# A change to a kernel

A Trainium2 kernel in raw Bass. Each change is traced through the code before it is run; then its result is given, and at the end why.

## The inputs

From the reference program:

~~~python
D_MODEL = 1024
BATCH = 1
SEQ = 256
DEPTH = 2
HEAD_DIM = 64
N_HEADS_A = 8
N_HEADS_B = 8
N_KV_B = 2
GQA_GROUP = N_HEADS_B // N_KV_B
DILATED_BRANCHES = ((128, 1), (512, 4), (2048, 16))
SWA_WINDOW = 128
BLK = 128
ROPE_THETA = 10000.0
D_FF = 3584
N_EXPERTS = 8
TOP_K = 2
RMS_EPS = 1e-5
WIDTH_A = N_HEADS_A * HEAD_DIM
WIDTH_B = N_HEADS_B * HEAD_DIM
KV_WIDTH_B = N_KV_B * HEAD_DIM
MIX_WIDTH = WIDTH_A + WIDTH_B
IN_SIZES = (WIDTH_A, WIDTH_A, WIDTH_A, WIDTH_B, KV_WIDTH_B, KV_WIDTH_B)
IN_WIDTH = sum(IN_SIZES)
IN_SPLITS = tuple(int(c) for c in np.cumsum(IN_SIZES)[:-1])
N_DENSE = (DEPTH + 1) // 2
N_MOE = DEPTH // 2
DEPTH_2 = 1
CTX_LEN = 256
GRID_W = 64
N_HEADS = 8
D_ATTN = N_HEADS * 2 * HEAD_DIM
D_HYENA = D_MODEL
SHORT_CONV = 3
FILTER_EMB = 33
FILTER_ORDER = 64
DECAY_TARGET = 1e-2
FAST_DECAY_PCT = 0.3
SLOW_DECAY_PCT = 1.5
D_FF_2 = 2816
Q_BLOCK = 128
N_MOD = 9
N_PROJ = 3 * D_HYENA + 3 * D_ATTN + 2 * D_MODEL
EPS = 1e-6
_drawn_inputs = setup_inputs
def setup_inputs(seed=0):
    out = dict(first_inputs(seed))
    for name, value in second_inputs(seed + 1).items():
        if name != "x":
            out[name + "_2"] = value
    return out
def setup_inputs(seed=0):
    import zlib
    import numpy as np
    out = dict(_drawn_inputs(seed))
    spreads = {}
    factors = {'mix_norm_a': 3.757,
     'mix_norm_b': 3.913,
     'sinks': 4.783,
     'ffn_norm': 3.191,
     'final_norm': 2.795,
     'b_ada_2': 3.733,
     'norm_g_2': 4.8,
     'hy_conv_b_2': 36.881,
     'filt_b1_2': 4.479,
     'filt_b2_2': 4.377,
     'filt_b3_2': 3.135,
     'filt_freq_2': 8.0,
     'lambda_k1_2': 24.632,
     'subln_g_2': 64.0,
     'lambda_q2_2': 3.835,
     'lambda_k2_2': 6.613}
    for name, (base, spread) in spreads.items():
        noise = np.random.default_rng([zlib.crc32(name.encode()), seed]).standard_normal(out[name].shape)
        drawn = base * np.exp(spread * noise) if base else spread * noise
        out[name] = jnp.asarray(drawn.astype(out[name].dtype))
    for name, factor in factors.items():
        out[name] = (out[name] * factor).astype(out[name].dtype)
    return out
~~~

## The kernel

This version passes the check below. Parts that the changes do not touch are left out, as marked.

~~~python
import math
from contextlib import ExitStack
import numpy as np
import concourse.bass as bass
from concourse import mybir
F32 = mybir.dt.float32
F32R = mybir.dt.float32r
I32 = mybir.dt.int32
U32 = mybir.dt.uint32
ALU = mybir.AluOpType
ACT = mybir.ActivationFunctionType
X = mybir.AxisListType.X
P = 128
SEQ = 256
D = 1024
KC = D // P
TILES = SEQ // P
HD = 64
THETA = 10000.0
FF = 3584
FF2 = 2816
NE = 8
QKV = 2304
BW = 512
FB = 256
NB1 = FF // FB
# ... lines 27 to 59 left out
    first = {k: v for k, v in parts.items()}
    parts = {}
    half = HD // 2
# ... lines 63 to 71 left out
    tt = t[:, None]
# ... lines 73 to 109 left out
def build(nc, t, out, AT1, N1, AT2, N2):
    ctx = ExitStack()
    with ctx:
# ... lines 113 to 118 left out
        with nc.sbuf_tensor("hTR", [P, KC, SEQ], F32R) as hTR:
            pass
        hT = sb("hT", [P, KC, SEQ])
        with nc.sbuf_tensor("hcTR", [P, KC, SEQ], F32R) as hcTR:
# ... lines 123 to 125 left out
        with nc.sbuf_tensor("ringL", [P, 2, KC, BW], F32R) as ringL:
            pass
        ringA = sb("ringA", [P, 2, KC, BW])
        with nc.sbuf_tensor("ringH", [P, 2, KC // 2, BW], F32R) as ringH:
            pass
        ringB = sb("ringB", [P, 2, FB // P, D])
# ... lines 132 to 142 left out
        sg = sb("sg", [P, 2, FB])
        hh = sb("hh", [P, 2, FB])
# ... lines 145 to 156 left out
        AR_N = 18688
        with nc.sbuf_tensor("arena", [P, AR_N], F32) as arena:
            pass
        with nc.sbuf_tensor("arenaR", [P, AR_N], F32R) as arenaR:
            pass
        with nc.sbuf_tensor("xs", [P, 2, KC, SEQ], F32R) as xs:
# ... lines 163 to 165 left out
        xgs = sb("xgs", [P, 2, KC, P], F32R)
        As = sb("As", [P, 2, 2, KC // 2, BW], F32R)
        Bs = sb("Bs", [P, FB // P, 2, D], F32R)
        hds = sb("hds", [P, 2, 2, FB // P, P], F32R)
        f32 = lambda v: v.bitcast(F32)
        def ar(off, *shape):
            n = int(np.prod(shape))
            assert off + n <= AR_N, (off, n)
            v = arena[:, off:off + n]
            if len(shape) == 1:
                return v
            if len(shape) == 2:
                return v.rearrange("p (a b) -> p a b", a=shape[0])
            return v.rearrange("p (a b c) -> p a b c", a=shape[0], b=shape[1])
        vec_row = arow[:, :, :].rearrange("p w n -> p (w n)")
        qkT = ar(0, 14, SEQ)
        S = [ar(3584, 4, 384), ar(5120, 4, 384)]
        PT = ar(6656, 4, 384)
# ... lines 184 to 189 stand in the diff
                return As[:, n % 2, h, :, :]
            if name[:3] == "out" and n == 0:
                return As[:, 1, h, :, :]
            return Bh[:, h, :, :] if n == 1 and name in ("out0", "out1", "wo") else ringH[:, h, :, :]
        xgT = ar(0, KC, P)
        ye = ar(1024, D)
        sel = ar(2048, TILES, P)
# ... lines 197 to 202 stand in the diff
        hs, hd, ha = ar(H0, TILES, D), ar(H0 + 2048, TILES, D), ar(H0 + 4096, TILES, D)
        flt = ar(H0 + 6144, 1024)
        decay = ar(H0 + 6144 + 1024, D)
        H0 -= D
        x0T, uT = ar(H0, KC, SEQ), ar(H0 + 2048, KC, SEQ)
        utok = ar(H0 + 4096, TILES, D)
# ... lines 209 to 234 left out
        ps = ctx.enter_context(nc.psum_tensor("ps", [P, 8, 512], F32))
# ... lines 236 to 241 left out
        ident = k1("ident")
# ... lines 243 to 246 left out
        A_full = [[sem(f"A_full{s}{h}") for h in range(2)] for s in range(2)]
        B_full = [sem(f"B_full{s}") for s in range(2)]
        A_lo_free = sem("A_lo_free")
        tile_done = sem("tile_done")
# ... lines 251 to 258 left out
        silu_done, h_ready, tp_done, hdT_ready, down_done, acc_free = (sem(n) for n in ("silu_done", "h_ready", "tp_done", "hdT_ready", "down_done", "acc_free"))
        A_high, A_split = sem("A_high"), sem("A_split")
        B_high, B_low = sem("B_high"), sem("B_low")
        hd_high = sem("hd_high")
        xs_high, xs_split, xr_high, xr_split, xg_high, xg_split = (sem(n) for n in ("xs_high", "xs_split", "xr_high", "xr_split", "xg_high", "xg_split"))
# ... lines 264 to 269 left out
        gathered, xg_ready, selg_tp, selgT_ready, mixed_back, added = (sem(n) for n in ("gathered", "xg_ready", "selg_tp", "selgT_ready", "mixed_back", "added"))
# ... lines 271 to 281 left out
        a, b, s, f, ja, jd, q, xc = 0, 0, 0, 0, 0, 0, 0, 0
        ph = {}
        A_LANDED, TILES_THROUGH, landed, through = [], [], [[0, 0], [0, 0]], 0
        SPLIT = {}
        def take(nb, loads, tiles):
            nonlocal a, through
            for _ in range(nb):
                landed[a % 2][0] += 16 * loads
                A_LANDED.append(landed[a % 2][0])
                through += tiles
                TILES_THROUGH.append(through)
                a += 1
        def proj(name, nb, tiles=2, by="both", split=False):
            nonlocal ja, jd, q
            ph[name] = dict(a=a, nb=nb, ja=ja, jd=jd, td=through, tiles=tiles, by=by, q=q, name=name)
            q += nb if split else 0
# ... lines 298 to 308 stand in the diff
            s += nb * TILES * times
            f += times
        def ada(name, n, row):
            ph[name] = dict(a=a, td=through, row=row, nb=n)
            for j in range(n):
                ADA[row + j] = a + j, through + j + 1
            take(n, 1, 1)
        ADA = {}
        proj("in0", 5, split=True)
        ada("ada0", 9, 0)
        proj("out0", 2, by="dve", split=True)
        ffn("dense", NB1)
        proj("in1", 5, split=True)
# ... lines 322 to 328 stand in the diff
        ph["z"] = dict(a=a, nb=6, td=through, q=q, name="z")
        q += 6
        take(6, 1, 4)
        proj("hyo", 2, split=True)
# ... lines 333 to 363 left out
        def pairs(eng, nb, first=0, straight=False):
            lo, hi = first // 2, nb // 2
# ... lines 366 to 377 left out
        def blocks(eng, nb, body, head=1):
            m = (nb - 1) // 2
            for i in range(head):
                body(i, 0, False)
                body(i, 1, False)
            with eng.Fori(head, m) as i:
                body(i, 0, False)
# ... lines 385 to 390 stand in the diff
            return ffn_count(p, T, e, i, u, tt, back) + (p["td"] - p["s"])
        def started(v):
            return not isinstance(v, int) or v > 0
        def emptied(p, i, u, tt):
            T = p["tiles"]
# ... lines 396 to 409 left out
        def _(sp):
            w2d = lambda ap: ap.rearrange("(k p) n -> p k n", p=P)
# ... lines 412 to 418 left out
            def load_A(a, n, w, width=BW, first=0):
                v = w2d(w)
                for h in range(2):
                    if a >= 2:
                        half_free(a, h)
                    sl = slice(4 * h, 4 * h + 4)
# ... lines 425 to 431 left out
            def load_ffn(p, wg, wu, wd, e=0, ring=None):
                nb = p["nb"]
                vd = wd.rearrange("(k p) n -> p k n", p=P)
                def A(n, i, u):
                    a0 = p["a"] + u
                    for h in range(2):
                        if isinstance(i, int) and i == 0 and a0 - 2 not in SPLIT:
                            half_free(a0, h)
                        else:
                            sp.wait_ge(A_split, e * (2 * nb) + i * 4 + (2 * (p["q"] + u) - 3 + h))
                        sl = slice(4 * h, 4 * h + 4)
                        sp.dma_start(ringA[:, a0 % 2, sl, 0:FB], w2d(wg)[:, sl, bass.ds(n * FB, FB)]).then_inc(A_full[a0 % 2][h], 16)
                        sp.dma_start(ringA[:, a0 % 2, sl, FB:BW], w2d(wu)[:, sl, bass.ds(n * FB, FB)]).then_inc(A_full[a0 % 2][h], 16)
                def B(n, i, u):
                    b0 = p["b"] + u
# ... lines 447 to 449 left out
                    sp.dma_start(ringB[:, b0 % 2, :, :], vd[:, bass.ds(n * 2, 2), :]).then_inc(B_full[b0 % 2], 16)
                A(0, 0, 0)
                A(1, 0, 1)
                if ring:
                    sp.wait_ge(*ring)
# ... lines 455 to 468 left out
                    B(nb - 1, m, 0)
                else:
                    B(nb - 1, m - 1, 1)
# ... lines 472 to 487 stand in the diff
                    if started(v):
                        sp.wait_ge(B_low, v)
                    sp.dma_start(ringB[:, b0 % 2, :, :], wd(e).rearrange("(k p) n -> p k n", p=P)[:, bass.ds(n * 2, 2), :]).then_inc(B_full[b0 % 2], 16)
# ... lines 491 to 520 left out
            for l in range(2):
                wi = t["w_in"][l * D:(l + 1) * D, :]
                p = ph[f"in{l}"]
                for n in range(5):
                    if l or n:
                        load_A(p["a"] + n, n, wi, FB if n == 4 else BW)
                    if l == 0 and n == 1:
                        sp.dma_start(fnrow[:, :], t["final_norm"].partition_broadcast(P)).then_inc(rows_in, 16)
                        sp.dma_start(sinkr[:, :, :].rearrange("p a b -> p (a b)"), t["sinks"].partition_broadcast(P)).then_inc(rows_in, 16)
                        sp.dma_start(rout[:, :, :], w2d(t["router"])).then_inc(rows_in, 16)
# ... lines 531 to 533 left out
                if l == 1:
                    load_ada(ph["adar"])
                if l == 0:
                    load_ffn(ph["dense"], t["dense_w_gate"], t["dense_w_up"], t["dense_w_down"])
            one = lambda w: lambda e: w[bass.ds(e, 1), :, :].rearrange("o k n -> (o k) n")
            load_experts(ph["moe"], one(t["moe_w_gate"]), one(t["moe_w_up"]), one(t["moe_w_down"]))
            g0 = t["w_ff_in_2"][0:D, 0:FF2], t["w_ff_in_2"][0:D, FF2:2 * FF2], t["w_ff_out_2"][0:FF2, :]
            load_ffn(ph["ff0c"], *g0)
            load_ffn(ph["ff0x"], *g0)
            kvc = lambda n: load_A(ph["kvc"]["a"] + n, n % 2, t["w_in_2"], first=(5 if n < 2 else 4) * D)
            kvc(0)
            kvc(1)
            sp.wait_ge(x_ready, XR["ff0x"])
            sp.dma_start(c2[:, :], t["const2"]).then_inc(c2_in, 16)
            sp.dma_start(flt[0:33, 0:64], t["filt_w1_2"]).then_inc(filt_in, 16)
# ... lines 549 to 576 left out
        def _(pe):
            mm = nc.tensor.matmul
            tr = nc.tensor.transpose
# ... lines 580 to 604 left out
                nb, T = p["nb"], p["tiles"]
# ... lines 606 to 629 left out
                nb, T = p["nb"], p["tiles"]
# ... lines 631 to 648 left out
            def feed(p, lhs, T, e=0, ready=None, xsm=None, after=None, head=1, leads=True, drains=True, rows=None, turns_free=None):
# ... lines 650 to 666 left out
                def gu(i, u, h):
                    a_ = e * (2 * nb) + i * 4 + (2 * (p["q"] + u) + h + 1)
                    for tt in range(T):
                        bank = tt if T == 2 else u
# ... lines 671 to 694 left out
                def down(i, u):
                    first = isinstance(i, int) and i == 0 and u == 0
                    for tt in range(T):
                        buf = tt if T == 2 else u
# ... lines 699 to 708 left out
                        m.then_inc(down_done, 2 // T)
                def body(i, u, last):
                    lead = leads and isinstance(i, int) and i == 0 and u == 0
                    prev = (i, 0) if u else (i - 1, 1)
                    if lead and rows:
                        gu_rows()
                        return
                    gu(i, u, 0)
                    if turns_free and isinstance(i, int):
                        turns_free(2 * i + u)
                    if not lead:
                        turn(*prev)
                    gu(i, u, 1)
                    if not lead:
                        down(*prev)
                    if after and isinstance(i, int):
                        after(2 * i + u)
                    if last and drains:
                        turn(i, u)
                        idle_products(4)
# ... lines 729 to 734 stand in the diff
                    pe.wait_ge(added, 2 * e - 2)
                for half in range(2):
                    for k in range(4):
                        for tt in range(TILES):
                            o = (4 * half + k) * P
                            last = mm(ps[:, 6 + half, k * P:(k + 1) * P], xn[:, tt, o:o + P], sel[:, tt, :], start=tt == 0, stop=tt == TILES - 1)
                    last.then_inc(gathered, 1)
            def scatter(e, tt):
                if tt == 0:
                    pe.wait_ge(selgT_ready, e + 1)
                    pe.wait_ge(acc_free, e + (moe["f"] + 1))
# ... lines 746 to 752 left out
            def expert(e):
                first, final = isinstance(e, int) and e == 0, isinstance(e, int) and e == NE - 1
                def after(n):
                    if n in (2, 3) and not first:
                        scatter(e - 1, n - 2)
                    if n == NB1 - 2:
                        pe.wait_ge(selg_ready, e + 1)
                        for tt in range(TILES):
                            last = tr(ps[:, 3, tt * P:(tt + 1) * P], selg[:, tt, :], ident)
# ... lines 762 to 768 stand in the diff
                if m in COL_OF:
                    if n:
                        pe.wait_ge(spread_copied, units_before(n))
                    both_rows = k1("pick").rearrange("p (w c) -> p w c", w=2)[:, :, 0]
                    for k in range(4):
                        last = mm(ps[:, bank, 2 * k:2 * k + 2], arow[:, n % 2, k * P:(k + 1) * P], both_rows, start=True, stop=True)
                    last.then_inc(spread, 1)
                else:
                    for q, (g, who) in enumerate(GATE_OF[m]):
                        pe.wait_ge(spread_copied, units_before(n) + q)
                        mm(ps[:, bank, :], k1("pick")[:, who * P:(who + 1) * P], arow[:, n % 2, :], start=True, stop=True).then_inc(spread, 1)
            def modulation(n, bank=1):
# ... lines 781 to 784 left out
                a0 = ADA[n][0]
                for k in range(KC):
                    if k % 4 == 0:
                        pe.wait_ge(A_full[a0 % 2][k // 4], A_LANDED[a0])
# ... lines 789 to 793 left out
            def heads(l):
                def head(h):
# ... lines 796 to 799 left out
                def turn_heads(c):
                    pe.wait_ge(rope_ready, 3 * l + (1 if c < 8 else 2 if c < 12 else 3))
                    before = c // 2 - 1 if c < 8 else 3 if c < 10 else c // 2
# ... lines 803 to 882 left out
            split_stream = lambda l, tt, k: xs[:, l, k, tt * P:(tt + 1) * P]
# ... lines 884 to 920 left out
            before, c0 = k1("before"), 2 * NE
# ... lines 922 to 929 left out
            with pe.If(pe.value_load(most[0:1, 0:1], min_val=0, max_val=SEQ) < CAP + 1):
# ... lines 931 to 933 left out
                    expert(e)
                expert(NE - 1)
                idle_products(3)
                for tt in range(TILES):
# ... lines 938 to 945 stand in the diff
                        turn_rows("ff0x", n - 1, hf)
            def x_rows_out(n):
                if n in (2, 3):
                    pe.wait_ge(pn_hi, PN["ff0x"]["hi"] + n - 1)
                    pe.wait_ge(pn_lo, PN["ff0x"]["lo"] + n - 1)
            feed(ph["ff0c"], split_stream, 2, ready=2 * ph["ff0c"]["xc"] + 1, xsm=xs_split, head=2, drains=False, after=x_rows, turns_free=x_rows_out)
            feed(ph["ff0x"], lambda l, tt, k: split_h[l][:, k, tt * P:(tt + 1) * P], 2, ready=2 * ph["ff0x"]["xc"] + 1, xsm=xs_split, leads=False)
            def context_tile(q):
                p, tt = ph["kvc"], q % 2
                a0 = p["a"] + q // 2
                if q >= 2:
                    pe.wait_ge(pj_act, p["ja"] + q - 1)
                for k in range(KC):
                    if tt == 0 and k % 4 == 0:
                        pe.wait_ge(A_full[a0 % 2][k // 4], A_LANDED[a0])
                    m = mm(ps[:, tt, :], hcT[:, k, tt * P:(tt + 1) * P], ringA[:, a0 % 2, k, :], start=k == 0, stop=k == KC - 1)
                    if tt == TILES - 1 and k == 3:
                        m.then_inc(A_lo_free, 1)
                m.then_inc(tile_done, 1)
# ... lines 965 to 1216 left out
        def _(act):
# ... lines 1218 to 1275 left out
                nb, T = p["nb"], p["tiles"]
# ... lines 1277 to 1279 left out
                        act.wait_ge(tile_done, i * (2 * T) + (u * T + tt + 1 + p["td"]))
                        A(dst(tt, n, cols), ps[:, bank(u, tt), 0:cols], func).then_inc(pj_act, 1)
            def A_parts(p, e, i, u, h, fresh=False):
                act.wait_ge(A_full[(p["a"] + u) % 2][h], e * (16 * p["nb"]) + i * 32 + A_LANDED[p["a"] + u])
                if fresh:
                    pass
                elif h == 0:
                    act.wait_ge(A_lo_free, e * p["nb"] + i * 2 + (p["a"] + u))
                else:
                    act.wait_ge(tile_done, e * (2 * p["nb"]) + i * 4 + TILES_THROUGH[p["a"] + u - 1])
                A(As[:, h, 0, :, :], ringA[:, (p["a"] + u) % 2, 4 * h:4 * h + 4, :], ACT.Copy).then_inc(A_high, 1)
# ... lines 1291 to 1298 left out
            def feed(p, T, e=0, ahead=False, head=1, leads=True, drains=True, before=None, split_rows=None):
# ... lines 1300 to 1307 left out
                def body(i, u, last):
                    if before and isinstance(i, int):
                        before(2 * i + u)
                    if not (leads and isinstance(i, int) and i == 0 and u == 0):
                        hidden(*((i, 0) if u else (i - 1, 1)))
                    nxt = (i + 1, 0) if u else (i, 1)
                    if not last or ahead:
                        A_parts(p, e, *nxt, 0)
                    if last and split_rows:
                        split_rows(0)
                    for tt in range(T):
                        act.wait_ge(tile_done, thru(p, T, e, i, u, tt))
                        v = ffn_count(p, T, e, i, u, tt, 3 - T)
                        if started(v):
                            act.wait_ge(h_ready, v)
                        A(sg[:, tt if T == 2 else u, :], ps[:, tt if T == 2 else u, 0:FB], ACT.Silu).then_inc(silu_done, 2 // T)
                    if not last or ahead:
                        A_parts(p, e, *nxt, 1)
                    if last and split_rows:
                        split_rows(1)
                    b0 = p["b"] + u
                    act.wait_ge(B_full[b0 % 2], e * (8 * nb) + i * 16 + 16 * (b0 // 2 + 1))
                    v = ffn_count(p, 2, e, i, u, 1, 1)
                    if started(v):
                        act.wait_ge(down_done, v)
                    A(Bs[:, :, 0, :], ringB[:, b0 % 2, :, :], ACT.Copy).then_inc(B_high, 1)
                    if last and drains:
                        hidden(i, u)
                blocks(act, nb, body, head)
            def spread_row(n, bank=1):
                m, half = n // 2, n % 2
                for q in range(UNITS[n]):
                    act.wait_ge(spread, units_before(n) + q + 1)
                    if m in COL_OF:
                        A(modT[:, COL_OF[m], 4 * half:4 * half + 4, :], ps[:, bank, 0:8].rearrange("p (k w) -> p k w", w=2), ACT.Copy).then_inc(spread_copied, 1)
                    else:
                        A(gateG[:, GATE_OF[m][q][0], half * BW:(half + 1) * BW], ps[:, bank, :], ACT.Copy).then_inc(spread_copied, 1)
            def modulation(n, bank=1):
                act.wait_ge(tile_done, ADA[n][1])
# ... lines 1347 to 1352 stand in the diff
            def keep_y(e):
                act.wait_ge(down_done, e * (2 * NB1) + (ph["moe"]["s"] + 2 * NB1))
                A(ye[:, :], ps[:, 4:6, :].rearrange("p a b -> p (a b)"), ACT.Copy).then_inc(acc_free, 1)
# ... lines 1356 to 1367 stand in the diff
            def rope_tables():
                act.wait_ge(vt_copied, 1)
                A(cT[:, :, 0:2].rearrange("p k w -> p w k"), vcol[:, 0, 96:112].rearrange("p (w k) -> p w k", w=2), ACT.Silu).then_inc(c_silu, 1)
                act.wait_ge(ang_ready, 1)
# ... lines 1372 to 1379 left out
            for l in range(2):
# ... lines 1381 to 1384 left out
                else:
                    act.wait_ge(tile_done, p["td"])
# ... lines 1387 to 1409 left out
                    act.wait_ge(tile_done, p["td"] + 2 * n + 1)
# ... lines 1411 to 1462 left out
                mix, ffn = f"mix{l}", f"ffn{l}"
# ... lines 1464 to 1481 left out
                nxt = ph["dense"] if l == 0 else ph["moe"]
# ... lines 1483 to 1512 left out
                    expert(e)
                expert(NE - 1)
            with act.Else():
# ... lines 1516 to 1523 stand in the diff
            for tt in range(TILES):
                tile_stats("ff0x", tt, x, [(x_ready, XR["final"])])
                tile_root(tt, tt + 1, D, 1e-6)
            def acc_squares(nm, *turned):
                act.wait_ge(*turned)
                act.wait_ge(down_done, ph[nm]["s"] + 2 * NB2)
                squares(lambda tt: ps[:, 4 + 2 * tt:6 + 2 * tt, :].rearrange("p a b -> p (a b)"), 1, 1e-6)
            def x_rows(n):
                if n in (2, 3):
                    tt = n - 2
                    scale, shift = mod_cols(0, 0)
                    act.wait_ge(pn_tp, PN["ff0x"]["tp"] + 2 * tt + 1)
# ... lines 1536 to 1538 left out
                if n == 3:
                    act.wait_ge(pn_hi, PN["ff0x"]["hi"] + 2)
                    act.wait_ge(pn_lo, PN["ff0x"]["lo"] + 2)
                    for h in range(2):
                        A(hcTR[:, 4 * h:4 * h + 4, :], hT[:, 4 * h:4 * h + 4, :], ACT.Copy).then_inc(xs_high, 1)
# ... lines 1544 to 1621 left out
                act.wait_ge(tile_done, p["td"] + 2 * n + 1)
# ... lines 1623 to 1656 left out
                    act.wait_ge(tile_done, p["td"] + tile + 1)
# ... lines 1658 to 1684 left out
                act.wait_ge(tile_done, p["td"] + tt + 1)
# ... lines 1686 to 1690 left out
                act.wait_ge(tile_done, p["td"] + 2 + tt + 1)
# ... lines 1692 to 1719 left out
        def _(dve):
# ... lines 1721 to 1777 left out
                nb, T = p["nb"], p["tiles"]
# ... lines 1779 to 1781 left out
                        dve.wait_ge(tile_done, n * T + tt + 1 + p["td"])
                        V.tensor_copy(dst(tt, n, cols), ps[:, bank(u, tt), 0:cols]).then_inc(pj_dve, 1)
            def add_out(p, n, tt):
                dve.wait_ge(tile_done, 2 * n + tt + 1 + p["td"])
# ... lines 1786 to 1794 left out
            def A_parts(p, e, i, u, h):
                dve.wait_ge(A_high, e * (2 * p["nb"]) + i * 4 + (2 * (p["q"] + u) + h + 1))
                V.tensor_tensor(As[:, h, 1, :, :], ringA[:, (p["a"] + u) % 2, 4 * h:4 * h + 4, :], f32(As[:, h, 0, :, :]), ALU.subtract).then_inc(A_split, 1)
# ... lines 1798 to 1800 left out
            def feed(p, T, e=0, ahead=False, head=1, leads=True, drains=True, after=None, split_rows=None, settles=True):
                nb = p["nb"]
                def hidden(i, u):
                    for tt in range(T):
                        buf = tt if T == 2 else u
                        dve.wait_ge(hd_high, ffn_count(p, T, e, i, u, tt))
                        flat = lambda v: v.rearrange("p a b -> p (a b)")
                        V.tensor_tensor(flat(hds[:, buf, 1, :, :]), ps[:, 2 + tt, 0:FB], f32(flat(hds[:, buf, 0, :, :])), ALU.subtract).then_inc(hdT_ready, 2 // T)
                def body(i, u, last):
                    if not (leads and isinstance(i, int) and i == 0 and u == 0):
                        hidden(*((i, 0) if u else (i - 1, 1)))
                    nxt = (i + 1, 0) if u else (i, 1)
                    if not last or ahead:
                        A_parts(p, e, *nxt, 0)
                    if last and split_rows:
                        split_rows(0)
                    for tt in range(T):
                        buf = tt if T == 2 else u
                        dve.wait_ge(silu_done, ffn_count(p, T, e, i, u, tt))
                        v = ffn_count(p, T, e, i, u, tt, 3 - T)
                        if started(v):
                            dve.wait_ge(tp_done, v)
                        V.tensor_tensor(hh[:, buf, :], sg[:, buf, :], ps[:, buf, FB:BW], ALU.mult).then_inc(h_ready, 2 // T)
                    if not last or ahead:
                        A_parts(p, e, *nxt, 1)
                    if last and split_rows:
                        split_rows(1)
                    dve.wait_ge(B_high, e * nb + i * 2 + (p["b"] + u + 1))
                    V.tensor_tensor(Bs[:, :, 1, :], ringB[:, (p["b"] + u) % 2, :, :], f32(Bs[:, :, 0, :]), ALU.subtract).then_inc(B_low, 1)
                    if after and isinstance(i, int):
                        after(2 * i + u)
                    if last and drains:
                        hidden(i, u)
# ... lines 1834 to 1839 stand in the diff
                flat = lambda v: v[:, bass.ds(e, 1), :].rearrange("p o t -> p (o t)")
                pcol, gcol = (small[:, 346:348], small[:, 348:350]) if gated else (small[:, 350:352], small[:, 352:354])
                V.tensor_copy(pcol, flat(slots))
                V.tensor_copy(gcol, flat(gates)).then_inc(col_ready, 1)
# ... lines 1844 to 1850 left out
            def dispatch(e):
                for half in range(2):
                    dve.wait_ge(gathered, 2 * e + (half + 1))
                    g = vcol[:, 0, 24 + 4 * half:28 + 4 * half].unsqueeze(2).broadcast_to([P, 4, P])
                    V.tensor_tensor(xgT[:, 4 * half:4 * half + 4, :], ps[:, 6 + half, :].rearrange("p (k s) -> p k s", k=4), g, ALU.mult).then_inc(xg_ready, 1)
# ... lines 1856 to 1859 left out
            def rows_part(e, h):
                dve.wait_ge(xg_high, 2 * e + (h + 1))
                V.tensor_tensor(xgs[:, 1, 4 * h:4 * h + 4, :], xgT[:, 4 * h:4 * h + 4, :], f32(xgs[:, 0, 4 * h:4 * h + 4, :]), ALU.subtract).then_inc(xg_split, 1)
            def expert(e):
                first, final = isinstance(e, int) and e == 0, isinstance(e, int) and e == NE - 1
                def after(n):
                    if n in (2, 3) and not first:
                        add(e - 1, n - 2)
                    if n == 3:
                        if not first:
                            dve.wait_ge(selg_tp, e)
                        one_hot(e, 2 * e + 2, True)
                        if not final:
                            dve.wait_ge(gathered, 2 * e + 2)
# ... lines 1874 to 1880 stand in the diff
                ch.done(V.reciprocal(rr[:, 0:2], std[:, 0:2]))
                for tt in range(TILES):
                    last = V.scalar_tensor_tensor(xn[:, tt, :], src(tt), rr[:, tt:tt + 1], gateG[:, g, :], ALU.mult, ALU.mult)
                if signal:
                    last.then_inc(acc_free, 1)
                    dve.wait_ge(acc_free, signal)
# ... lines 1887 to 1959 left out
                    dve.wait_ge(tile_done, p["td"] + 2 * n + 2)
# ... lines 1961 to 2111 left out
            with dve.If(dve.value_load(most[0:1, 0:1], min_val=0, max_val=SEQ) < CAP + 1):
# ... lines 2113 to 2118 left out
                    expert(e)
                expert(NE - 1)
                for tt in range(TILES):
                    add(NE - 1, tt)
# ... lines 2123 to 2129 stand in the diff
                    for tt in range(TILES):
                        last = V.scalar_tensor_tensor(x[:, tt, :], acc(tt), gcol[:, tt:tt + 1], x[:, tt, :], ALU.mult, ALU.add)
                    last.then_inc(acc_free, 1)
                x_parts(hT, 0, xr_high, xr_split)
# ... lines 2134 to 2136 left out
                dve.wait_ge(acc_free, 1 + NE)
            dve.sem_inc(x_ready, 1)
            x_parts(hcT, ph["ff0c"]["xc"])
            dve.wait_ge(nrm_std, SQ["final"])
# ... lines 2141 to 2144 left out
            dve.wait_ge(x_ready, XR["final"])
            for tt in range(TILES):
                tile_scale("ff0x", tt, x, tt + 1)
# ... lines 2148 to 2263 left out
                dve.wait_ge(tile_done, p["td"] + 2 * n + 2)
# ... lines 2265 to 2332 left out
                dve.wait_ge(tile_done, p["td"] + 2 * n + tt + 1)
# ... lines 2334 to 2417 left out
~~~

## The check

Each version is built for the chip and then run in the instruction-level simulator with its race detector on. The run must end, and the outputs must be finite and agree with the reference within bounds. A version can fail by a data race, a semaphore race, a deadlock, NaN or inf, wrong values, a read of memory that it has not written, or a refusal by the build. The simulator fills memory that was never written with NaN and refuses most reads of bytes that still belong to an earlier tile.

## Change 1, to the kernel above

~~~diff
--- before.py
+++ after.py
@@ -184,6 +184,7 @@
         qkv = ar(13072, TILES, QKV)
         kdup = ar(17680, TILES, 2 * P)
         O = qkv[:, :, 0:D]
+        BX = arenaR[:, 12288:16384].rearrange("p (q r n) -> p q r n", q=2, r=2)
         Bh = Bs[:, :, :, :].rearrange("p q r n -> p (q r n)").rearrange("p (h k n) -> p h k n", h=2, k=KC // 2)
         def high(name, n, h):
             if name[:2] == "in":
@@ -197,6 +198,7 @@
         selg = ar(2304, TILES, P)
         selgT = ar(2560, TILES, P)
         chosen = ar(2816, TILES, NE)
+        sgW, hhW = ar(3072, TILES, BW), ar(4096, TILES, BW)
         KF = ar(0, 5, D)
         c2 = ar(5120, N2)
         H0 = 5120 + N2
@@ -298,11 +300,11 @@
             take(nb, 1, tiles)
             ja += {"both": nb * tiles // 2, "act": nb * tiles}.get(by, 0)
             jd += {"both": nb * tiles // 2, "dve": nb * tiles}.get(by, 0)
-        def ffn(name, nb, times=1):
+        def ffn(name, nb, times=1, loads=2):
             nonlocal b, s, f, q, xc
             ph[name] = dict(a=a, b=b, s=s, f=f, nb=nb, td=through, q=q, xc=xc)
             SPLIT.update((a + n, q + n) for n in range(nb * times))
-            take(nb * times, 2, TILES)
+            take(nb * times, loads, TILES)
             q += nb * times
             xc += 1 if name in ("ff0c", "ff0x") else 0
             b += nb * times
@@ -322,7 +324,7 @@
         ada("ada1", 7, 9)
         proj("out1", 2, by="dve", split=True)
         ada("adar", 2, 16)
-        ffn("moe", NB1, NE)
+        ffn("moe", NB1, NE, loads=1)
         ffn("ff0c", NB2)
         ffn("ff0x", NB2)
         proj("kvc", 4, by="act")
@@ -385,6 +387,10 @@
                 body(i, 1, False)
             for n in range(2 * m, nb):
                 body(m, n % 2, n == nb - 1)
+        def unit_landed(p, e, i, u):
+            if isinstance(e, int) and isinstance(i, int):
+                return A_LANDED[p["a"] + e * p["nb"] + 2 * i + u]
+            return e * (8 * p["nb"]) + i * 16 + A_LANDED[p["a"] + u]
         def ffn_count(p, T, e, i, u, tt, back=0):
             return e * (2 * p["nb"]) + i * 4 + (2 * u + (tt + 1) * (2 // T) - 2 * back + p["s"])
         def thru(p, T, e, i, u, tt, back=0):
@@ -472,16 +478,14 @@
             def load_experts(p, wg, wu, wd):
                 nb = p["nb"]
                 def A(e, i, u):
-                    n, a0 = i * 2 + u, p["a"] + u
-                    g, up = wg(e), wu(e)
+                    a0 = p["a"] + u
                     for h in range(2):
                         if isinstance(e, int) and isinstance(i, int) and i == 0:
                             half_free(a0, h)
                         else:
                             sp.wait_ge(A_split, e * (2 * nb) + i * 4 + (2 * (p["q"] + u) - 3 + h))
                         sl = slice(4 * h, 4 * h + 4)
-                        sp.dma_start(ringA[:, a0 % 2, sl, 0:FB], w2d(g)[:, sl, bass.ds(n * FB, FB)]).then_inc(A_full[a0 % 2][h], 16)
-                        sp.dma_start(ringA[:, a0 % 2, sl, FB:BW], w2d(up)[:, sl, bass.ds(n * FB, FB)]).then_inc(A_full[a0 % 2][h], 16)
+                        sp.dma_start(ringA[:, a0 % 2, sl, :], w2d((wg, wu)[u](e))[:, sl, bass.ds(i * BW, BW)]).then_inc(A_full[a0 % 2][h], 16)
                 def B(e, i, u):
                     n, b0 = i * 2 + u, p["b"] + u
                     v = e * nb + i * 2 + (b0 - 1)
@@ -729,6 +733,60 @@
                         down(i, u)
                 blocks(pe, nb, body, head)
             moe = ph["moe"]
+            def gate_or_up(e, i, u, h, T, lhs, ready, rows_split_):
+                for tt in range(T):
+                    bank = u if T == 1 else 2 * u + tt
+                    if h == 0:
+                        full, half = ffn_count(moe, 2, e, i - 1, 1, 1), ffn_count(moe, 2, e, i, 0, tt, 2)
+                        if T == 2 and u == 0 and started(half):
+                            pe.wait_ge(hdT_ready, half)
+                        if started(full):
+                            pe.wait_ge(h_ready if u else silu_done, full)
+                    if tt == 0:
+                        pe.wait_ge(A_split, e * (2 * NB1) + i * 4 + (2 * (moe["q"] + u) + h + 1))
+                        if isinstance(i, int) and i == 0 and u == 0:
+                            pe.wait_ge(rows_split_, ready + h)
+                    for k in range(4 * h, 4 * h + 4):
+                        for n, (l, r) in enumerate(((0, 0), (0, 1), (1, 0))):
+                            m = mm(ps[:, bank, :], lhs(l, tt, k), As[:, h, r, k % 4, :], start=k == 0 and n == 0, stop=k == KC - 1 and n == 2)
+                    if h == 1:
+                        m.then_inc(tile_done, 2 // T)
+                if h == 0:
+                    m.then_inc(A_lo_free, 1)
+            def turn_part(e, i, u, T, bank=2, follows=True):
+                for tt in range(T):
+                    pe.wait_ge(h_ready, ffn_count(moe, T, e, i, 1, tt))
+                    v = ffn_count(moe, T, e, i, u, tt, 1)
+                    if follows and started(v):
+                        pe.wait_ge(hdT_ready, v)
+                    for q in range(2):
+                        src = hh[:, u, q * P:(q + 1) * P] if T == 1 else hhW[:, tt, u * FB + q * P:u * FB + (q + 1) * P]
+                        m = tr(ps[:, bank if T == 1 else tt, q * P:(q + 1) * P], src, ident)
+                    m.then_inc(tp_done, 2 // T)
+            def down_part(e, i, u, T, weights=Bs, qs=range(2)):
+                first = isinstance(i, int) and i == 0 and u == 0
+                for tt in range(T):
+                    if first and tt == 0:
+                        pe.wait_ge(acc_free, e + moe["f"])
+                    pe.wait_ge(hdT_ready, ffn_count(moe, T, e, i, u, tt))
+                    if tt == 0:
+                        pe.wait_ge(B_low, e * NB1 + i * 2 + (moe["b"] + u + 1))
+                    for q in qs:
+                        for n, (l, r) in enumerate(((0, 0), (0, 1), (1, 0))):
+                            for half in range(2):
+                                m = mm(ps[:, 4 + 2 * tt + half, :], hds[:, u if T == 1 else tt, l, q, :], weights[:, q, r, half * 512:(half + 1) * 512],
+                                       start=first and q == 0 and n == 0, stop=q == 1 and n == 2, skip_group_check=True)
+                    if 1 in qs:
+                        m.then_inc(down_done, 2 // T)
+            def all_tokens(e):
+                def body(i, u, last):
+                    for h in range(2):
+                        gate_or_up(e, i, u, h, 2, split_stream, 1, xr_split)
+                    if u:
+                        for part in range(2):
+                            turn_part(e, i, part, 2)
+                            down_part(e, i, part, 2)
+                blocks(pe, NB1, body)
             def gather(e):
                 pe.wait_ge(sel_ready, e + 1)
                 if not isinstance(e, int) or e >= 2:
@@ -762,7 +820,25 @@
                         last.then_inc(selg_tp, 1)
                         if not final:
                             gather(e + 1)
-                feed(moe, lambda l, tt, k: xgs[:, l, k, :], 1, e, 2 * e + 1, xg_split, after, head=2, leads=first, drains=final)
+                def body(i, u, last):
+                    lead = first and isinstance(i, int) and i == 0
+                    gate_or_up(e, i, u, 0, 1, lambda l, tt, k: xgs[:, l, k, :], 2 * e + 1, xg_split)
+                    if not lead:
+                        turn_part(e, i - 1, u, 1)
+                    gate_or_up(e, i, u, 1, 1, lambda l, tt, k: xgs[:, l, k, :], 2 * e + 1, xg_split)
+                    if last and final:
+                        down_part(e, i - 1, u, 1, qs=(0,))
+                        turn_part(e, i, 0, 1)
+                        pe.wait_ge(selgT_ready, e + 1)
+                        turn_part(e, i, 1, 1, 3, False)
+                        down_part(e, i - 1, u, 1, qs=(1,))
+                        down_part(e, i, 0, 1, BX)
+                        down_part(e, i, 1, 1)
+                    elif not lead:
+                        down_part(e, i - 1, u, 1)
+                    if isinstance(i, int):
+                        after(2 * i + u)
+                blocks(pe, NB1, body, 2)
             def spread_row(n, bank=1):
                 m, half = n // 2, n % 2
                 pe.wait_ge(row_copied, n + 1)
@@ -938,8 +1014,8 @@
                     scatter(NE - 1, tt)
             with pe.Else():
                 with pe.Fori(0, NE - 1) as e:
-                    feed(moe, split_stream, 2, e, 1, xr_split)
-                feed(moe, split_stream, 2, NE - 1, 1, xr_split)
+                    all_tokens(e)
+                all_tokens(NE - 1)
             def x_rows(n):
                 if n in (1, 2):
                     for hf in range(2):
@@ -1347,6 +1423,51 @@
                 if n >= 2:
                     act.wait_ge(spread, units_before(n - 1))
                 A(arow[:, n % 2, :], ps[:, bank, :], ACT.Copy).then_inc(row_copied, 1)
+            def unit_high(e, i, u, h):
+                p = ph["moe"]
+                act.wait_ge(A_full[(p["a"] + u) % 2][h], unit_landed(p, e, i, u))
+                if h == 0:
+                    act.wait_ge(A_lo_free, e * NB1 + i * 2 + (p["a"] + u))
+                else:
+                    act.wait_ge(tile_done, e * (2 * NB1) + i * 4 + TILES_THROUGH[p["a"] + u - 1])
+                A(As[:, h, 0, :, :], ringA[:, (p["a"] + u) % 2, 4 * h:4 * h + 4, :], ACT.Copy).then_inc(A_high, 1)
+            def part_high(e, i, u, T, bank=2):
+                p = ph["moe"]
+                for tt in range(T):
+                    act.wait_ge(tp_done, ffn_count(p, T, e, i, u, tt))
+                    v = ffn_count(p, T, e, i, u, tt, 3 - T)
+                    if started(v):
+                        act.wait_ge(down_done, v)
+                    A(hds[:, u if T == 1 else tt, 0, :, :].rearrange("p a b -> p (a b)"), ps[:, bank if T == 1 else tt, 0:FB], ACT.Copy).then_inc(hd_high, 2 // T)
+            def gate_silu(e, i, T):
+                p = ph["moe"]
+                for tt in range(T):
+                    act.wait_ge(tile_done, thru(p, T, e, i, 0, tt))
+                    v = ffn_count(p, 2, e, i - 1, 1, 1)
+                    if started(v):
+                        act.wait_ge(h_ready, v)
+                    A(sg[:, :, :].rearrange("p u n -> p (u n)") if T == 1 else sgW[:, tt, :], ps[:, tt, :], ACT.Silu).then_inc(silu_done, 4 // T)
+            def down_high(e, i, u, dst=Bs, back=1):
+                p = ph["moe"]
+                b0 = p["b"] + u
+                act.wait_ge(B_full[b0 % 2], e * (8 * NB1) + i * 16 + 16 * (b0 // 2 + 1))
+                v = ffn_count(p, 2, e, i, u, 1, back)
+                if back and started(v):
+                    act.wait_ge(down_done, v)
+                A(dst[:, :, 0, :], ringB[:, b0 % 2, :, :], ACT.Copy).then_inc(B_high, 1)
+            def all_tokens(e):
+                def body(i, u, last):
+                    nxt = (i + 1, 0) if u else (i, 1)
+                    for h in range(2):
+                        unit_high(e, *nxt, h)
+                    if u == 0:
+                        gate_silu(e, i, 2)
+                        down_high(e, i, 0)
+                    else:
+                        part_high(e, i, 0, 2)
+                        down_high(e, i, 1)
+                        part_high(e, i, 1, 2)
+                blocks(act, NB1, body)
             def rows_part(e, h):
                 act.wait_ge(xg_ready, 2 * e + (h + 1))
                 A(xgs[:, 0, 4 * h:4 * h + 4, :], xgT[:, 4 * h:4 * h + 4, :], ACT.Copy).then_inc(xg_high, 1)
@@ -1356,12 +1477,36 @@
             def expert(e):
                 first, final = isinstance(e, int) and e == 0, isinstance(e, int) and e == NE - 1
                 def before(n):
-                    if n == 1 and not first:
+                    if n == 2 and not first:
                         keep_y(e - 1)
                     if n == NB1 - 1:
                         act.wait_ge(selg_tp, e + 1)
                         A(selgT[:, :, :].rearrange("p a b -> p (a b)"), ps[:, 3, 0:TILES * P], ACT.Copy).then_inc(selgT_ready, 1)
-                feed(ph["moe"], 1, e, True, 2, first, final, before, None if final else lambda h: rows_part(e + 1, h))
+                def body(i, u, last):
+                    if isinstance(i, int):
+                        before(2 * i + u)
+                    lead = first and isinstance(i, int) and i == 0
+                    nxt = (i + 1, 0) if u else (i, 1)
+                    if not lead:
+                        part_high(e, i - 1, u, 1)
+                    unit_high(e, *nxt, 0)
+                    if last and not final:
+                        rows_part(e + 1, 0)
+                    if u == 0:
+                        gate_silu(e, i, 1)
+                    unit_high(e, *nxt, 1)
+                    if last and not final:
+                        rows_part(e + 1, 1)
+                    if last and final:
+                        down_high(e, i, 0, BX, 0)
+                        part_high(e, i, 0, 1)
+                        part_high(e, i, 1, 1, 3)
+                        down_high(e, i, 1, Bs, 2)
+                    elif u:
+                        down_high(e, i, 0)
+                    elif not lead:
+                        down_high(e, i - 1, 1)
+                blocks(act, NB1, body, 2)
                 if final:
                     keep_y(e)
             col = lambda r: (lambda k: vcol[:, 0, r + k:r + k + 1])
@@ -1516,8 +1661,8 @@
                 act.wait_ge(pn_lo, PN["ffn1"]["lo"] + 2)
                 x_parts(hT, None, xr_high)
                 with act.Fori(0, NE - 1) as e:
-                    feed(ph["moe"], 2, e, True)
-                feed(ph["moe"], 2, NE - 1, True)
+                    all_tokens(e)
+                all_tokens(NE - 1)
             act.wait_ge(x_ready, XR["moe"])
             x_parts(hcT, call["ff0c"])
             squares(lambda tt: x[:, tt, :], 1, 1e-5)
@@ -1834,6 +1979,28 @@
                 blocks(dve, nb, body, head)
                 if drains and settles:
                     dve.wait_ge(down_done, e * (2 * nb) + (p["s"] + 2 * nb))
+            def unit_low(e, i, u, h):
+                A_parts(ph["moe"], e, i, u, h)
+            def part_low(e, i, u, T, bank=2):
+                flat = lambda v: v.rearrange("p a b -> p (a b)")
+                for tt in range(T):
+                    buf = u if T == 1 else tt
+                    dve.wait_ge(hd_high, ffn_count(ph["moe"], T, e, i, u, tt))
+                    V.tensor_tensor(flat(hds[:, buf, 1, :, :]), ps[:, bank if T == 1 else tt, 0:FB], f32(flat(hds[:, buf, 0, :, :])), ALU.subtract).then_inc(hdT_ready, 2 // T)
+            def gate_times_up(e, i, T):
+                p = ph["moe"]
+                for tt in range(T):
+                    dve.wait_ge(silu_done, ffn_count(p, T, e, i, 1, tt))
+                    dve.wait_ge(tile_done, thru(p, T, e, i, 1, tt))
+                    v = ffn_count(p, 2, e, i - 1, 1, 1)
+                    if started(v):
+                        dve.wait_ge(tp_done, v)
+                    flat = lambda w: w[:, :, :].rearrange("p u n -> p (u n)")
+                    V.tensor_tensor(flat(hh) if T == 1 else hhW[:, tt, :], flat(sg) if T == 1 else sgW[:, tt, :], ps[:, 1 if T == 1 else 2 + tt, :], ALU.mult).then_inc(h_ready, 4 // T)
+            def down_low(e, i, u, dst=Bs):
+                p = ph["moe"]
+                dve.wait_ge(B_high, e * NB1 + i * 2 + (p["b"] + u + 1))
+                V.tensor_tensor(dst[:, :, 1, :], ringB[:, (p["b"] + u) % 2, :, :], f32(dst[:, :, 0, :]), ALU.subtract).then_inc(B_low, 1)
             def acc(tt):
                 return ps[:, 4 + 2 * tt:6 + 2 * tt, :].rearrange("p a b -> p (a b)")
             def one_hot(e, n, gated):
@@ -1874,7 +2041,33 @@
                             one_hot(e + 1, 2 * e + 3, False)
                     if n == NB1 - 2 and not final:
                         dispatch(e + 1)
-                feed(ph["moe"], 1, e, True, 2, first, final, after, None if final else lambda h: rows_part(e + 1, h))
+                def body(i, u, last):
+                    lead = first and isinstance(i, int) and i == 0
+                    nxt = (i + 1, 0) if u else (i, 1)
+                    if not lead:
+                        part_low(e, i - 1, u, 1)
+                    unit_low(e, *nxt, 0)
+                    if last and not final:
+                        rows_part(e + 1, 0)
+                    if u:
+                        gate_times_up(e, i, 1)
+                    unit_low(e, *nxt, 1)
+                    if last and not final:
+                        rows_part(e + 1, 1)
+                    if last and final:
+                        down_low(e, i, 0, BX)
+                        part_low(e, i, 0, 1)
+                        part_low(e, i, 1, 1, 3)
+                        down_low(e, i, 1)
+                    elif u:
+                        down_low(e, i, 0)
+                    elif not lead:
+                        down_low(e, i - 1, 1)
+                    if isinstance(i, int):
+                        after(2 * i + u)
+                blocks(dve, NB1, body, 2)
+                if final:
+                    dve.wait_ge(down_done, e * (2 * NB1) + (ph["moe"]["s"] + 2 * NB1))
             def post(name, src, g, stream, signal):
                 dve.wait_ge(nrm_std, SQ[name])
                 dve.wait_ge(mods_ready, 4)
@@ -2123,7 +2316,20 @@
                 dve.wait_ge(added, TILES * NE)
             with dve.Else():
                 def all_tokens(e):
-                    feed(p, 2, e, True)
+                    def body(i, u, last):
+                        nxt = (i + 1, 0) if u else (i, 1)
+                        if u:
+                            gate_times_up(e, i, 2)
+                        for h in range(2):
+                            unit_low(e, *nxt, h)
+                        if u == 0:
+                            down_low(e, i, 0)
+                        else:
+                            part_low(e, i, 0, 2)
+                            down_low(e, i, 1)
+                            part_low(e, i, 1, 2)
+                    blocks(dve, NB1, body)
+                    dve.wait_ge(down_done, e * (2 * NB1) + (p["s"] + 2 * NB1))
                     dve.wait_ge(acc_free, e + 1)
                     V.tensor_copy(gcol, gates[:, bass.ds(e, 1), :].rearrange("p o t -> p (o t)")).then_inc(gcol_ready, 1)
                     dve.wait_ge(gcol_ready, e + 1)
~~~

### Trace

1. The diff in order:
 - `BX`: `arenaR` columns 12288–16383.
 - `sgW`, `hhW`: arena 3072–4095 and 4096–5119.
 - `ffn(..., loads=)`: moe registers 16 per half in `A_LANDED`. `unit_landed` is new.
 - SP `load_experts.A`: one 512-wide load per half; u=0 gate, u=1 up.
 - PE: `gate_or_up`, `turn_part`, `down_part`, `all_tokens` and a new expert body. In the expert body (T=1) banks 0, 1 hold gate and up, 2 and 3 turns, 4 and 5 the sum.
 - ACT: `unit_high`, `part_high`, `gate_silu`, `down_high`; `keep_y` moves to n=2.
 - DVE: `unit_low`, `part_low`, `gate_times_up`, `down_low`; Else bodies replaced.

2. Weights. 3584/512 = 7 pairs, NB1 = 14 units. Pair i loads columns 512i to 512i+511; part u turns `hh[:, u, ...]`, rows 512i+256u. `B` uses n = 2i+u at 256 rows, the same ones. `blocks` with m=6 and head=2 gives i=0, 1, Fori 2–5, then 6.

3. `A_full`. Each slot gets 7 units of 16 per expert, 112 = 8·14, as `e * (8 * p["nb"])` says. Does the look-ahead past the last expert count wrongly, since ff0c still loads twice? Last call: e=7, (i,u)=(7,0), both ints, so `A_LANDED[p["a"] + 98 + 14]`, ff0c's first entry, which includes 32. For a Fori e, the next unit is another moe unit, +16. Closed by the int branch.

4. Totals. `silu_done` and `h_ready` add `4 // T` per tile, 4 per pair; `tile_done`, `tp_done`, `hd_high`, `hdT_ready`, `down_done` add 2 per unit; `A_lo_free` 1. `A_high` and `A_split` stay at 2, `B_high` and `B_low` at 1. All match `ffn_count`, so ff0c bases hold. The split final down at (5,1) increments only under `if 1 in qs`, once.

5. PSUM banks, T=1. Gate i writes bank 0 after `silu_done` ≥ 28e+4i+s, pair i−1's SiLU. Up writes bank 1 after `h_ready` of the same count, the DVE read. Turns write bank 2 after the previous unit's `hdT_ready`; DVE reads it after `hd_high`, so ACT and DVE do not meet there. The Trainium skill's PSUM page calls any same bank and quadrant overlap a collision; these waits exclude it. `gate_times_up` has one PSUM input (bank 1) and one SBUF input, both starting at partition 0, legal.

6. SBUF reuse. `hh` pair i waits `tp_done` = 4i, both old parts turned. PE turns (i−1,1) between the halves of up unit i, ahead of the `tile_done` that DVE also awaits. `sg` waits `h_ready` of pair i−1. `hds[:, u]` uses back=2 for T=1: the down two units earlier is done. `Bs` for (i,0) waits `down_done` 4i; for (i,1), 4i+2. `As` halves await `A_lo_free` and `tile_done` of the preceding unit.

7. First trips, e=0. Both u of i=0 are lead: no turn or down. Body (0,1): SiLU is already queued, DVE multiplies, and B(0,0) is split. Body (1,0): PE turns and adds (0,0) with `first` true, so the matmuls start both banks 4 and 5 after `acc_free`. Middle trip i=3: u=0 handles part (2,0), u=1 part (2,1); B(2,1) is split at the end of body (3,0), before PE needs it in (3,1).

8. Expert boundary. For e=1, i=0, `down_part(e, -1, u)` is not `first`, so it continues the old sum. Expert 0's last down is PE body (0,1). `keep_y(0)` stands before ACT body (1,0) and precedes the fresh start by `acc_free`. Scatter at `after(2)` follows. Moving it from n=1 to n=2 is what the later drain requires. Does the next expert overwrite `xgs` early? `rows_part(e+1,0)` follows `unit_high(7,0,0)`, which awaited `A_lo_free` of unit 13; half 1 follows unit 13's `tile_done`.

9. Could SP starve the now later B splits? B(n) is split in body n+1, after A(n+2). B(n+2) needs it, so A(n+2) must be issued before B(n+2). The loop order is left out, so this is not fully closed. At the end, B(7,6,1) needs `B_low` of (5,1), reached in body (6,0); ff0c's A(0) needs the split of (6,0), reached in (5,1). Neither needs the final body, so the final `unit_high(7,0)` is served.

10. Final drain. PE: half of down (5,1), turn (6,0) into bank 2, `selgT_ready`, turn (6,1) into bank 3, rest of (5,1), (6,0) from `BX`, (6,1) from `Bs`. ACT copied bank 3 at n=13 before that wait. ACT then writes `BX` high, hds for (6,0) after down (5,0), hds for (6,1) after down (5,1), and `Bs` with back=2, which is again down (5,1). PE needs only the two turns to finish (5,1). No cycle. Both q and both r of `BX` are written before `B_low` releases the read.

11. `BX` memory. It lies over `qkv` (from 13072), whose attention use is over by the experts; xgT, `ye`, `sel` and `selg` end below 2832. The hyena constants `c2` and `flt` are loaded only after `x_ready` at ff0x. 16384 is below 18688; the view is F32R like `Bs`. Some arena names are left out; no printed name lives there now.

12. Else path. Turns reuse banks 0, 1; the next gate's half-wait (4i−3 for tt=0) looks short, yet PE itself awaited all of pair i−1's `hdT_ready` in `down_part`. That closes. Is `sgW` clear of the all-token operand? `arena` and `arenaR` are released with `pass`, and `xs` is allocated next; if the allocator reuses the place, as the other paired names suggest, `xs` covers arena 0–4095 and `sgW` overlaps xs[1, 4:8], read by later units. That would spoil values there. The branch runs only if `most` exceeds CAP. 256 tokens × 2 choices over 8 experts average 64; CAP and the routing are left out, so entry is not shown.

13. Weighing. The sparse branch is consistent in every count and buffer traced. The possible fault is step 12's overlap, dependent on a branch that average load makes unlikely. The unseen SP order in step 9 is a smaller risk. The riskiest access on the running path is the final `BX` and bank 3 drain, closed by `B_low`, `selgT_ready` and `down_high(e, i, 1, Bs, 2)`. The forecast is a pass.

Verdict before the run: it passes the check (chance of passing: 73 in 100).

### Result

The version failed with a data race.

~~~text
RaceCondition: Single-core race (core 0)
WRITE(arenaR) without proper synchronization with prior op READ(Bs) which is PE instruction #6781, but this WRITE is only synchronized with PE instructions through #6776.
Prior Instruction I-4582 :  PE Matmult out=[dt.float32@ps_set+2048:[[4096, 128], [1, 512]]] in=[dt.float32r@Bs_set:[[4096, 128], [1, 512]], dt.float32r@hds_set+768:[[1024, 128], [1, 128]]] start_tensor_calc=False stop_tensor_calc=False tile_size=(128, 128) tile_position=(0, 0) 
Current Instruction I-10951 : ACT Activation wait:S[B_full0]>=1008 out=[dt.float32r@arenaR_set+12288:[[18688, 128], [2048, 2], [1, 1024]]] in=[dt.float32@ringB_set:[[4096, 128], [1, 2048]], 0, 1, 0] func=ActivationFunctionType.Copy  update:S[B_high]++1
~~~

## Trying a fix

ACT's write is `down_high(e, i, 0, BX, 0)`, B(6,0), with no `down_done` wait; its other waits reach PE #6776, unit 13's last product. PE #6781 is the fifth product of `down_part(e, i - 1, u, 1, qs=(0,))`, reading Bs 0-511. So `BX` lies on `Bs`. `arena` is released, and `xgs`, `As`, `Bs`, `hds` follow. Likely starts are 2832 (where `chosen` ends), 4880, 13072 (where `qkv` starts) and 17168. BX 12288-13311 then meets Bs 0-239, and also the end of `As`. The placement line set this off. A wait would protect only reads already made, so 4096 dead columns are needed: `xgT` with `ye`, and `xgs`, all finished by unit 13. `sgW`, `hhW` have the same slip in Else, over `xs` and `As`; `hT` is dead there after `x_parts`.

~~~diff
--- before.py
+++ after.py
@@ -185,5 +185,5 @@
         kdup = ar(17680, TILES, 2 * P)
         O = qkv[:, :, 0:D]
-        BX = arenaR[:, 12288:16384].rearrange("p (q r n) -> p q r n", q=2, r=2)
+        BX = arenaR[:, 0:5664].rearrange("p (q m) -> p q m", q=2)[:, :, 0:2048].rearrange("p q (r n) -> p q r n", r=2)
         Bh = Bs[:, :, :, :].rearrange("p q r n -> p (q r n)").rearrange("p (h k n) -> p h k n", h=2, k=KC // 2)
         def high(name, n, h):
@@ -199,5 +199,5 @@
         selgT = ar(2560, TILES, P)
         chosen = ar(2816, TILES, NE)
-        sgW, hhW = ar(3072, TILES, BW), ar(4096, TILES, BW)
+        sgW, hhW = (hT[:, 4 * h:4 * h + 4, :].rearrange("p k s -> p (k s)").rearrange("p (a b) -> p a b", a=TILES) for h in range(2))
         KF = ar(0, 5, D)
         c2 = ar(5120, N2)
~~~

`BX` now covers 0-2047 and 2832-4879. Before ACT writes it, unit 13's `tile_done` covers the last reads of `xgs`, the split of `xgT` and the scatter from `ye`. `keep_y` rewrites `ye` only after every `down_done`. In Else, `xr_split` orders the reads of `hT` before `sgW`. No count changes. The main risk is the inferred start 2832; a left-out user or a fault further on is the rest. A pass is likely. Chance of passing: 80 in 100.

The patched version passed the check.

The run confirms that the relocated `BX` ends the overlap; the starts 2832, 4880, 13072 and 17168 stay inferred, because the lines that would fix them are left out, and the patched version was not run on a chip. No wait changed and the separate drain buffer stays, so the change is not undone. "4096 dead columns are needed" is too strong: by the waits traced, `Bs` in place of `BX` on PE, ACT and DVE, with `back=1` in both final `down_high` calls, should also serve (not run). The `sgW`, `hhW` move is not proven: nothing printed shows that the run took the Else branch.

## Why change 1 failed

The rule is in the code: names allocated after a closed `with` block can share its bytes, and accesses conflict by bytes, not by names. Before the change every down block of the experts was split into `Bs` after a `down_done` wait. The Trainium skill's architecture page calls unsynced access to the same memory a real hazard. On a chip (not run) the sums can come out wrong, because weights can be overwritten before PE reads them.

The trace in hindsight. Step 11 failed: "no printed name lives there now". It compared `BX` with arena names and took "the view is F32R like `Bs`" as enough, without asking where `Bs` lies. The printed order, `arenaR` closed by `pass` and then `xgs`, `As`, `Bs` and `hds`, was the clue. Step 12 saw this reuse for `xs` but did not carry it to the tensors that follow.

Step 10 treats `Bs` and `BX` as separate. With shared bytes, `back=0` is unsafe, and `down_high(e, i, 1, Bs, 2)`, which waits only for down (5,1), can also overwrite `BX` before down (6,0) reads it. By the inferred starts, columns 12288-13071 are also the end of `As`, which `unit_low(e, *nxt, 1)` fills with the low part of ff0c's first unit; a `down_done` wait would not save that. Step 13 then called that drain closed by semaphores and a copy order that cannot see aliasing.

Step 12's `sgW` overlap with `xs` is likely real but was not reported; the patched version moves both scratch buffers into `hT`. Step 12 did not check `hhW`, which by the inferred starts covers the first 240 columns of `As`.

To carry over. When a change places a new buffer in a tensor whose `with` block has already closed, add up the sizes of the tensors allocated afterwards and check every one the new range covers, including the buffer it is meant to spare.
